# A change to a kernel

A Trainium2 kernel in raw Bass. Each change is traced through the code before it is run; then its result is given, and at the end why.

## The inputs

From the reference program:

~~~python
D_MODEL = 1024
BATCH = 1
SEQ = 256
DEPTH = 2
DEC_BATCH = 8
DEC_SEQ = 8
PAST_LEN = 1024
PAGE_SIZE = 128
N_A = DEPTH // 2
N_B = DEPTH - N_A
GLA_HEADS = 4
GLA_DK = D_MODEL // 2
GLA_DV = D_MODEL
GLA_DKH = GLA_DK // GLA_HEADS
GLA_DVH = GLA_DV // GLA_HEADS
GLA_GATE_RANK = 16
GLA_GATE_TAU = 16.0
GLA_CHUNK = 64
GLA_IN = 2 * GLA_DK + 2 * GLA_DV + GLA_GATE_RANK
FOX_HEADS = 8
FOX_HD = D_MODEL // FOX_HEADS
FOX_DIM = FOX_HEADS * FOX_HD
FOX_BLOCK_Q = 128
FOX_BF_MIN = 2.0
FOX_BF_MAX = 12.0
KV_OUT = 2 * FOX_DIM + FOX_HEADS
N_EXPERTS = 64
TOP_K = 8
N_GROUPS = 8
TOPK_GROUPS = 4
D_EXPERT = 256
D_SHARED = 256
ROUTED_SCALE = 2.5
EXPERT_BLOCK = 128
DEEPNORM_ALPHA = (2 * DEPTH) ** 0.25
DEEPNORM_BETA = (8 * DEPTH) ** -0.25
LN_EPS = 1e-5
RMS_EPS = 1e-6
kernel_name = 'yoco_gla_fox_moe_decoder_step'
~~~

The reference program's inputs, by name, type and shape:

~~~text
x_prompt: float32 [1, 256, 1024]
x_sample: float32 [8, 8, 1024]
c_prompt: float32 [1, 1024]
c_sample: float32 [8, 1024]
state_gla: float32 [1, 8, 4, 128, 256]
cache_k: float32 [80, 128, 8, 128]
cache_v: float32 [80, 128, 8, 128]
cache_logf: float32 [80, 128, 8]
page_table: int32 [8, 8]
gla_w_in: float32 [1, 1024, 3088]
gla_w_a2: float32 [1, 16, 512]
gla_b_a: float32 [1, 512]
gla_norm_g: float32 [1, 256]
gla_w_o: float32 [1, 1024, 1024]
kv_w_mod: float32 [1024, 2048]
kv_b_mod: float32 [2048]
kv_w: float32 [1024, 2056]
fox_b_f: float32 [8]
fox_w_q: float32 [1, 1024, 1024]
fox_w_o: float32 [1, 1024, 1024]
ada_w: float32 [2, 1024, 6144]
ada_b: float32 [2, 6144]
ln_g: float32 [2, 2, 1024]
ln_b: float32 [2, 2, 1024]
router_w: float32 [2, 1024, 64]
router_bias: float32 [2, 64]
exp_w_gate: float32 [2, 64, 1024, 256]
exp_w_up: float32 [2, 64, 1024, 256]
exp_w_down: float32 [2, 64, 256, 1024]
sh_w_gate: float32 [2, 1024, 256]
sh_w_up: float32 [2, 1024, 256]
sh_w_down: float32 [2, 256, 1024]
~~~

## The kernel

This version passes the check below. Parts that the changes do not touch are left out, as marked.

~~~python
from contextlib import ExitStack
import concourse.bass as bass
import numpy as np
from concourse import mybir
F32 = mybir.dt.float32
I32 = mybir.dt.int32
ALU = mybir.AluOpType
ACT = mybir.ActivationFunctionType
AX = mybir.AxisListType.X
ds = bass.ds
P = 128
D = 1024
KT = D // P
SEQ, DB, DT = 256, 8, 8
TOK = SEQ + DB * DT
# ... lines 16 to 20 left out
FH, HD = 8, 128
PAGES, PAGE = 8, 128
PAST = PAGES * PAGE
# ... lines 24 to 42 left out
class BankRing:
# ... lines 44 to 49 left out
    def bank(self, job):
# ... lines 51 to 55 left out
    def wait_full(self, eng, job):
        n, k = divmod(self.at[job], len(self.banks))
        eng.wait_ge(self.full[k], n + 1)
# ... lines 59 to 73 left out
        self.eng, self.sem, self.base, self.n = eng, sem, 0, 0
# ... lines 75 to 79 left out
    def run(self, ins):
        self.do(ins)
        self.settle()
class WeightRing:
    def __init__(self):
        self.pos, self.loads, self.owner, self.items = 0, [0] * UNITS, [None] * UNITS, {}
    def take(self, key, units, freed_by, loads=1):
# ... lines 87 to 97 left out
        self.items[key] = (u, self.loads[u], list(waits.values()))
# ... lines 99 to 112 left out
def hybrid_trunk_step(nc, W, O):
    ctx = ExitStack()
    sems = {}
    def sem(name):
        if name not in sems:
            sems[name] = ctx.enter_context(nc.semaphore(name))
        return sems[name]
# ... lines 120 to 125 left out
    with ctx:
# ... lines 127 to 142 left out
        ident = sb("ident", [P, P])
        ones = sb("ones", [P, P])
        upto = sb("upto", [P, P])
        before = sb("before", [P, P])
# ... lines 147 to 175 left out
        stat = sb("stat", [P, 64])
        psum = [ctx.enter_context(nc.psum_tensor(f"bank{i}", [P, 512], F32)) for i in range(8)]
# ... lines 178 to 247 left out
        kTp = carve(FH * SEQ, FH, SEQ)
        kTs = carve(FH * 64, FH, 64)
        qT = carve(FH * TOK, FH, TOK)
        vp = carve(2 * D, 2, D)
        kt_sb = carve(2 * PAST, 2, PAST)
# ... lines 253 to 260 left out
        lf_t = carve(3 * FH, 3, FH)
        lf_m = carve(3 * FH, 3, FH)
        f_s = carve(FH)
        nf_s = carve(FH)
# ... lines 265 to 272 stand in the diff
        def tile_rows(t):
            return TILES[t][1]
        def ring_pair(unit):
            return ring[:, unit:unit + 2, :].rearrange("p a (c n) -> p (a c) n", n=512)
        def state_of(t):
            return (upto64, same64, group64, 2) if t < ST else (upto8, same8, group8, 8)
        moe_pe = ["router_full"] * 3 + ["rank_full"] * 3
        moe_act = ["sigmoid_ready"] * 3 + ["sh_silu_ready"] * 3
        moe_dve = ["chosen", "chosen", "route_done", "chosen", "route_done", "route_done",
                   "over_ready", "tab2_ready", "index_ready", "diag_ready"]
        events = {
# ... lines 284 to 300 stand in the diff
            for n, e_name in enumerate(order):
                counts.setdefault(e_name, []).append(n + 1)
                owner_of[e_name] = s_name
        signalled = {s_name: 0 for s_name in events}
        def wait(eng, event, n):
            eng.wait_ge(sem(owner_of[event]), counts[event][n - 1])
        def signal(event):
            s_name = owner_of[event]
            assert events[s_name][signalled[s_name]] == event, (event, signalled[s_name])
            signalled[s_name] += 1
            return sem(s_name)
# ... lines 312 to 316 left out
        plan_jobs += [("kv", j, t) for j in range(4) for t in range(3)] + [("w_q", h) for h in range(FH)]
# ... lines 318 to 321 left out
        stages = ["gla", "gla_o", "moe0", "kv", "fox", "fox_o", "moe1"]
        turn_jobs = [("lf",)]
        for s in stages:
# ... lines 325 to 327 left out
            if s == "kv":
                turn_jobs += [("kT", j, t) for j in range(2) for t in range(3)]
        turn = BankRing(sem, "turn", [3, 4], turn_jobs)
        adas = BankRing(sem, "ada", [5, 6], range(ADA_N))
        def last_use(ring_of_banks, job):
            n, b = divmod(ring_of_banks.at[job], len(ring_of_banks.banks))
# ... lines 334 to 337 left out
        def plan():
# ... lines 339 to 359 left out
            for j in range(4):
                wr.take(("kv", j), 2, last_use(lin, ("kv", j, 2)))
# ... lines 362 to 380 left out
        mods = ["gla", "moe0", "kv", "fox", "moe1"]
# ... lines 382 to 502 left out
        def _(pool):
# ... lines 504 to 560 left out
            def dispatch(l):
                pool.wait_ge(sem("u_ready"), 3 * (stages.index(f"moe{l}") + 1))
# ... lines 563 to 645 left out
            pool.wait_ge(sem("u_ready"), 3 * (stages.index("fox") + 1))
# ... lines 647 to 651 left out
            for n in (2, 3):
                pool.wait_ge(sem(f"kv_out{n}"), 32)
# ... lines 654 to 679 left out
        def u_ready(eng, stage, t):
            eng.wait_ge(sem("u_ready"), 3 * SI[stage] + t + 1)
        @block.scalar
        def _(act):
# ... lines 684 to 710 left out
            def load_modulation(n, l, which):
                load_mod(n, mscale, f"scale_{which}", l, sem("mod_loaded"))
                load_mod(n, mshift, f"shift_{which}", l, sem("mod_loaded"))
# ... lines 714 to 718 left out
            def turned(stage):
                for t, (t0, r) in enumerate(TILES):
                    for half in range(2):
                        job = (stage, t, half)
                        turn.wait_full(act, job)
                        act.copy(uT[:, 4 * half:4 * half + 4, t0:t0 + r],
                                 psum[turn.bank(job)][:, :].rearrange("p (c n) -> p c n", c=4)[:, :, 0:r])\
                           .then_inc(turn.is_free(job), 1)
# ... lines 727 to 745 left out
            turn.wait_full(act, ("lf",))
            act.copy(lf_pages[:, 0, :].rearrange("p (j h b) -> p h b j", j=PAGES, h=FH),
                     psum[turn.bank(("lf",))][:, :].rearrange("p (h b j) -> p h b j", h=FH, b=DB))\
               .then_inc(turn.is_free(("lf",)), 1)
# ... lines 750 to 757 left out
            act.copy(alrT[:, :], psum[7][0:RANK, 0:TOK]).then_inc(signal("alrT_ready"), 1)
# ... lines 759 to 780 left out
            for t in range(3):
# ... lines 782 to 784 left out
                act.activation(z_neg[0:r, :], z_neg[0:r, :], ACT.Ln, bias=ones[0:r, 0:1]).then_inc(signal("z_log_ready"), 1)
            def load_state(b):
                if b >= 2:
                    wait(act, "sup_ready", b - 1)
# ... lines 789 to 792 left out
            for t in range(3):
# ... lines 794 to 799 left out
                act.activation(egT[:, :, 0:groups], psum[2][:, 0:GH * groups].rearrange("p (h g) -> p h g", h=GH),
                               ACT.Exp).then_inc(signal("e_ready"), 1)
                run.settle()
                wait(act, "end_gap_ready", t + 1)
                act.activation(e_end[0:r, :], e_end[0:r, :], ACT.Exp).then_inc(signal("e_end_ready"), 1)
# ... lines 805 to 815 left out
                act.copy(diag, src).then_inc(signal("qdT_ready"), 1)
                if t == ST:
                    for b in range(DB):
                        if b + 2 < DB:
                            load_state(b + 2)
                        wait(act, "sup_ready", b + 1)
# ... lines 822 to 833 left out
                act.activation(stat[0:r, 48:52], stat[0:r, 0:4], ACT.Sqrt, scale=1.0 / GV, bias=eps[0:r, 1:2])\
                   .then_inc(signal("rms_ready"), 1)
# ... lines 836 to 838 left out
            u_ready(act, "gla_o", 2)
            load_gate(0)
            load_modulation(1, 0, "m")
            turned("gla_o")
            std(0)
            def moe_front(l):
                stage = f"moe{l}"
                for t in range(3):
                    t0, r = TILES[t]
                    u_ready(act, stage, t)
                    act.dma_start(u_d[2 * t0:2 * (t0 + r), :].rearrange("(p a) n -> p a n", a=2),
                                  u[0:r, t, :].rearrange("p (a n) -> p a n", a=2)).then_inc(sem(f"u_stored{t}"), 16)
                turned(stage)
# ... lines 852 to 857 left out
                for t in range(3):
                    r = tile_rows(t)
                    lin.wait_full(act, ("sh_gu", l, t))
                    if t:
                        turn.wait_full(act, ("h_sh", l, t - 1))
                    act.activation(h_sh[0:r, :], psum[lin.bank(("sh_gu", l, t))][0:r, 0:FE], ACT.Silu)\
# ... lines 864 to 866 left out
                    turn.wait_full(act, ("h_sh", l, t))
                    act.copy(hT_sh[:, :, 0:r], psum[turn.bank(("h_sh", l, t))][:, 0:2 * P]
                             .rearrange("p (f n) -> p f n", f=2)[:, :, 0:r]).then_inc(turn.is_free(("h_sh", l, t)), 1)
# ... lines 870 to 872 left out
            def shared_down(l, t):
                r = tile_rows(t)
                for j in range(2):
                    job = ("sh_d", l, j, t)
                    lin.wait_full(act, job)
                    act.copy(ysh[0:r, t, j * 512:(j + 1) * 512], psum[lin.bank(job)][0:r, :]).then_inc(lin.is_free(job), 1)
            def experts(l):
                base = l * NE
                def y_out(e, s, n_stored):
# ... lines 882 to 884 left out
                    act.copy(y_sb[:, s, :], psum[3 + s][:, :]).then_inc(sem("y_ready"), 1)
                def one(e, s, i, first=False):
                    act.wait_ge(h_full, e + (base + 1))
                    act.activation(sil[:, s, :], psum[s][:, 0:P], ACT.Silu).then_inc(sem("sil_ready"), 1)
                    if not first:
# ... lines 890 to 895 left out
                for e in range(3):
                    one(e, e, 0, first=(e == 0))
# ... lines 898 to 919 left out
            def overflow(l):
                done = sem(f"act_over{l}")
                def body(j):
# ... lines 923 to 925 left out
                    act.copy(y_sb[:, 0, :], psum[3][:, :]).then_inc(done, 1)
# ... lines 927 to 930 left out
            def load_pairs(l):
                act.wait_ge(sem("pairs_stored"), l + 1)
                for n in range(6):
                    t, half = divmod(n, 2)
                    t0, r = TILES[t]
                    if n == 2 and l == 0:
                        load_modulation(2, 1, "kv")
# ... lines 938 to 950 left out
            before_overflow(0)
            experts(0)
            overflow(0)
# ... lines 954 to 961 stand in the diff
                if slot is None:
                    dst = vp[0:r, t, (j - 2) * 512:(j - 1) * 512]
                else:
                    if slot >= 4:
                        n_before = (slot - 4) // 4 + 1
                        act.wait_ge(sem(f"kv_out{slot % 4}"), 16 * n_before)
                        if slot - 4 < 6:
                            turn.wait_full(act, ("kT",) + KV_SLOTS[slot - 4][0])
                    dst = kv_rows[0:r, slot % 4, :]
                act.copy(dst, psum[lin.bank(job)][0:r, :]).then_inc(lin.is_free(job), 1)
                lin.wait_freed(act, job)
                out = O[("k" if j < 2 else "v") + ("_prompt" if t < ST else "_sample")]\
                    .rearrange("b t h d -> (b t) (h d)")
# ... lines 975 to 983 stand in the diff
            act.dma_start(O["logf_sample"].rearrange("b t h -> (b t) h"), lf[0:64, 2, :]).then_inc(sem("v_stored"), 16)
            wait(act, "f_ready", 1)
            act.dma_start(fq_d, f_s[0:64, :]).then_inc(sem("v_stored"), 16)
            for b in range(DB):
# ... lines 988 to 1013 stand in the diff
                act.wait_ge(kt_full, g * 8 + (2 * i + 1))
                if i >= 2:
                    act.wait_ge(sem("s_full"), g * 4 + (i - 1))
                act.copy(kt_sb[:, i % 2, 0:512], psum[0][:, :]).then_inc(sem("kt_act"), 1)
            def probs_turned(g):
                act.wait_ge(sem("pt_full"), g * 3 + 1)
                act.copy(pT[:, 0:4, :].rearrange("p a b -> p (a b)"), psum[5][:, :]).then_inc(sem("pt_act"), 1)
# ... lines 1021 to 1029 stand in the diff
                   .then_inc(sem("exp_ready"), 1)
            for s in range(2):
                fox_group(s, s, first=(s == 0))
            with act.Fori(1, DB) as b:
# ... lines 1034 to 1038 left out
            wait(act, "o_prompt_done", 2 * FH)
            for b in range(DB):
                act.dma_start(u[b * DT:(b + 1) * DT, ST, :].rearrange("p (k n) -> p k n", n=HD),
                              dram(og_d, b * 2 * P * HD, [[HD, DT], [32 * HD, FH], [1, HD]])).then_inc(sem("og_loaded"), 16)
            load_gate(2)
            load_modulation(4, 1, "m")
# ... lines 1045 to 1047 left out
            turned("fox_o")
# ... lines 1049 to 1063 left out
            for n in range(4):
                act.wait_ge(sem(f"kv_out{n}"), 32)
        @block.vector
        def _(dve):
            run = Steps(dve, sem("dve_step"))
            stt, tt, ts = dve.scalar_tensor_tensor, dve.tensor_tensor, dve.tensor_scalar
            def side(m, t):
                return m[0:tile_rows(t), 0 if t < ST else 1, :]
            def add_ada(n):
# ... lines 1073 to 1076 left out
                tt(ada_out[:, n % 4, :], psum[adas.bank(n)][:, 0:P], ada_bias[:, n % 4, :], ALU.add)\
# ... lines 1078 to 1080 left out
            def modulate_tile(n, t):
                r = tile_rows(t)
                dve.wait_ge(sem("mod_loaded"), 16 * 18 * (n + 1))
                run.run(stt(u[0:r, t, :], side(mscale, t), 1.0, x[0:r, t, :], ALU.add, ALU.mult))
                tt(u[0:r, t, :], u[0:r, t, :], side(mshift, t), ALU.add).then_inc(sem("u_ready"), 1)
            def modulate(n):
                for t in range(3):
                    modulate_tile(n, t)
            def norm_tile(n, t):
                r = tile_rows(t)
                xt = x[0:r, t, :]
                st, mv, rstd = stat[0:r, 32:44], stat[0:r, 44:46], stat[0:r, 46:47]
# ... lines 1093 to 1097 left out
                run.do(stt(xt, xt, mv[:, 0:1], ln[0:r, 0, :], ALU.subtract, ALU.mult))
                dve.wait_ge(sem("std_ready"), 3 * n + t + 1)
                run.run(dve.reciprocal(rstd, stat[0:r, 47:48]))
                stt(xt, xt, rstd, ln[0:r, 1, :], ALU.mult, ALU.add).then_inc(sem("ln_done"), 1)
            def residual(n, name, mod):
                dve.wait_ge(sem("gate_loaded"), 16 * 11 * (n + 1))
                for t in range(3):
                    r = tile_rows(t)
                    for j in range(2):
# ... lines 1107 to 1109 left out
                        stt(u[0:r, t, cols], side(mgate, t)[:, cols], 1.0, psum[lin.bank(job)][0:r, :],
                            ALU.add, ALU.mult).then_inc(lin.is_free(job), 1)
                    lin.wait_drained(dve, (name, 1, t))
                    run.run(stt(x[0:r, t, :], x[0:r, t, :], ALPHA, u[0:r, t, :], ALU.mult, ALU.add))
# ... lines 1114 to 1120 left out
            modulate(0)
# ... lines 1122 to 1128 left out
            for t in range(3):
# ... lines 1130 to 1133 left out
                stt(z_neg[0:r, :], z, -1.0, z, ALU.mult, ALU.min).then_inc(signal("z_neg_ready"), 1)
                wait(dve, "z_log_ready", t + 1)
                run.run(stt(z, z, 0.0, z_neg[0:r, :], ALU.min, ALU.subtract))
                ts(z, z, 1.0 / TAU, None, ALU.mult).then_inc(signal("la_ready"), 1)
            for t in range(3):
                r = tile_rows(t)
                mask, _, _, groups = state_of(t)
                wait(dve, "e_ready", t + 1)
                tt(e_end[0:r, :], psum[1][0:r, :], cum_sb[0:r, :], ALU.subtract).then_inc(signal("end_gap_ready"), 1)
                tt(q[0:r, t, :], q[0:r, t, :], e_cum[0:r, :], ALU.mult).then_inc(signal("qd_ready"), 1)
                tt(kd[0:r, :], k[0:r, t, :], kd[0:r, :], ALU.mult).then_inc(signal("kd_ready"), 1)
                wait(dve, "e_end_ready", t + 1)
                wait(dve, "kd_ready", t + 1)
                tt(k[0:r, t, :], k[0:r, t, :], e_end[0:r, :], ALU.mult).then_inc(signal("ke_ready"), 1)
# ... lines 1148 to 1151 left out
                tt(att[0:r, :, 0:r], psum[5][0:r, :].rearrange("p (h n) -> p h n", h=GH)[:, :, 0:r],
                   mask[0:r, 0:r].unsqueeze(1).to_broadcast([r, GH, r]), ALU.mult).then_inc(signal("att_ready"), 1)
# ... lines 1154 to 1168 left out
                else:
                    def own_keys(b):
                        if b >= 2:
                            wait(dve, "upd_full", 3 + b)
                        ts(kem[b % 2][0:r, :], k[0:r, t, :], group8[:, b:b + 1], None, ALU.mult)\
                            .then_inc(signal("kem_ready"), 1)
                    own_keys(0)
                    for b in range(DB):
# ... lines 1177 to 1183 left out
                        dve.nop().then_inc(signal("sup_ready"), 1)
                wait(dve, "rms_ready", t + 1)
# ... lines 1186 to 1190 left out
                tt(u[0:r, t, :], u[0:r, t, :], gs[0:r, t, :], ALU.mult).then_inc(sem("u_ready"), 1)
            residual(0, "gla_wo", 1)
            def choose(l, t):
# ... lines 1194 to 1222 left out
                ts(w, w, R[:, 5, 25:26], ROUTED, ALU.mult, ALU.mult).then_inc(signal("chosen"), 1)
            def place(l, t):
# ... lines 1225 to 1228 left out
                run.run(tt(pl, pl, sel[0:r, t, :], ALU.mult))
# ... lines 1230 to 1233 left out
                run.run(tt(e3, e3, wgt[0:r, t, :].unsqueeze(1).to_broadcast([r, TOPK, NE]), ALU.mult))
                run.run(dve.tensor_reduce(w8[0:r, t, :], e3, AX, ALU.add))
                ts(place_i[0:r, t, :], place8[0:r, t, :], 1.0, None, ALU.subtract).then_inc(signal("route_done"), 1)
            def moe_front(l):
# ... lines 1238 to 1244 left out
                for t in range(3):
                    r = tile_rows(t)
                    wait(dve, "sh_silu_ready", 3 * l + t + 1)
                    tt(h_sh[0:r, :], h_sh[0:r, :], psum[lin.bank(("sh_gu", l, t))][0:r, FE:2 * FE], ALU.mult)\
                        .then_inc(lin.is_free(("sh_gu", l, t)), 1)
                for b in range(1, BLOCKS):
                    run.do(ts(ov_row[:, (b - 1) * NE:b * NE], psum[7][0:1, NE:2 * NE], float(CAP * b), None, ALU.is_gt))
                run.settle()
                run.run(tt(ov_row, ov_row, ov_code[:, :], ALU.mult))
# ... lines 1254 to 1257 left out
                run.run(ts(ov_idx[0:1, :], ov_top[0:1, :], -1.0, 1000.0, ALU.mult, ALU.add))
                ts(ov_e[0:1, :], ov_idx[0:1, :], NE - 1, None, ALU.bitwise_and).then_inc(signal("over_ready"), 1)
# ... lines 1260 to 1266 left out
                turn.wait_full(dve, job)
                run.run(dve.tensor_copy(yidx, psum[turn.bank(job)][:, 0:BLOCKS * NE]))
                run.run(ts(xidx, yidx, 3, None, ALU.arith_shift_right))
                run.do(ts(xidx, xidx, 2.0, half_id[:, 0:1], ALU.mult, ALU.add))
                ts(yidx, yidx, 2.0, half_id[:, 0:1], ALU.mult, ALU.add).then_inc(turn.is_free(job), 1)
                run.settle()
                turn.wait_freed(dve, job)
                dve.nop().then_inc(signal("index_ready"), 1)
            def experts(l):
# ... lines 1276 to 1284 left out
                def one(e, s, first=False, fetch=True, turn_next=True):
# ... lines 1286 to 1288 left out
                    tt(hs[:, s, :], sil[:, s, :], psum[s][:, P:2 * P], ALU.mult).then_inc(sem("h_ready"), 1)
# ... lines 1290 to 1293 left out
                    if not first:
# ... lines 1295 to 1297 left out
                for t in range(3):
                    r = tile_rows(t)
                    run.do(tt(diag[t], ident[0:r, 0:r].unsqueeze(1).to_broadcast([r, TOPK, r]),
                              w8[0:r, t, :].unsqueeze(2).to_broadcast([r, TOPK, r]), ALU.mult))
# ... lines 1302 to 1304 left out
                for e in range(3):
                    one(e, e, first=(e == 0))
# ... lines 1307 to 1312 left out
            def overflow(l):
                wait(dve, "over_ready", l + 1)
                done = sem(f"over_dve{l}")
                def body(j):
# ... lines 1317 to 1319 left out
                    tt(hs[:, 0, :], sil[:, 0, :], psum[0][:, P:2 * P], ALU.mult).then_inc(done, 1)
# ... lines 1321 to 1323 left out
            def combine(l, mod=None):
                dve.wait_ge(sem("gate_loaded"), 16 * 11 * (2 * l + 2))
                for t in range(3):
# ... lines 1327 to 1329 left out
                    for j in range(TOPK):
                        ins = stt(y, y_pairs[0:r, 0, j, :], w8[0:r, t, j:j + 1], y, ALU.mult, ALU.add)
# ... lines 1332 to 1337 left out
                    tt(y, y, psum[lin.bank(job)][0:r, :], ALU.add).then_inc(lin.is_free(job), 1)
                    dve.wait_ge(sem("pairs_used"), 3 * l + t + 1)
                    lin.wait_freed(dve, job)
                    run.run(stt(u[0:r, t, :], side(mgate, t), 1.0, ysh[0:r, t, :], ALU.add, ALU.mult))
                    run.run(stt(x[0:r, t, :], x[0:r, t, :], ALPHA, u[0:r, t, :], ALU.mult, ALU.add))
                    norm_tile(2 * l + 1, t)
                    if mod is not None:
                        dve.wait_ge(sem("ln_done"), 3 * (2 * l + 1) + t + 1)
                        modulate_tile(mod, t)
            moe_front(0)
# ... lines 1348 to 1353 stand in the diff
                    job = ("kT", j, t)
                    turn.wait_full(dve, job)
                    src = psum[turn.bank(job)][:, :].rearrange("p (h n) -> p h n", h=4)[:, :, 0:r]
                    dst = kTp[:, 4 * j:4 * j + 4, t0:t0 + r] if t < ST else kTs[:, 4 * j:4 * j + 4, :]
                    dve.tensor_copy(dst, src).then_inc(turn.is_free(job), 1)
            turn.wait_drained(dve, ("kT", 1, 2))
            wait(dve, "lf_full", 1)
            run.do(dve.memset(lf[:, :, :], 0.0))
            run.do(dve.memset(lf_t[:, :, :], 0.0))
# ... lines 1363 to 1367 left out
            stt(lf_t[:, :, :], lf[:, :, :], -1.0, lf[:, :, :], ALU.mult, ALU.min).then_inc(signal("lf_neg_ready"), 1)
            wait(dve, "lf_log_ready", 1)
            stt(lf[:, :, :], lf[:, :, :], 0.0, lf_t[:, :, :], ALU.min, ALU.subtract).then_inc(signal("lf_ready"), 1)
            wait(dve, "f_full", 1)
            run.do(dve.tensor_copy(f_p[:, 0, :], psum[5][:, 64:64 + FH]))
            run.do(dve.tensor_copy(f_p[:, 1, :], psum[6][:, 64:64 + FH]))
            run.do(ts(nf_s[0:64, :], psum[7][0:64, 64:64 + FH], -1.0, None, ALU.mult))
            run.do(dve.tensor_copy(f_s[0:64, :], psum[7][0:64, 64:64 + FH]))
            run.settle()
# ... lines 1377 to 1406 stand in the diff
                run.do(dve.tensor_copy(qz[:, s, :, 0:DT], qT[:, 4 * s:4 * s + 4, ds(b * DT + SEQ, DT)]))
                dve.tensor_copy(kn[:, s, :, :], kTs[:, 4 * s:4 * s + 4, ds(b * DT, DT)]).then_inc(sem("kn_ready"), 1)
            def keys_turned(g, i):
                dve.wait_ge(kt_full, g * 8 + (2 * i + 2))
                if i >= 2:
                    dve.wait_ge(sem("s_full"), g * 4 + (i - 1))
                dve.tensor_copy(kt_sb[:, i % 2, 512:1024], psum[1][:, :]).then_inc(sem("kt_dve"), 1)
            def group_out(g, s):
                dve.wait_ge(fo_full, g + 1)
                run.run(dve.reciprocal(stat[:, 20 + s:21 + s], stat[:, 18 + s:19 + s]))
                ts(og[:, s, :], psum[7][:, 256:256 + HD], stat[:, 20 + s:21 + s], None, ALU.mult)\
# ... lines 1418 to 1420 left out
                run.do(dve.tensor_copy(pTn[0:DT, :], psum[7][0:DT, 0:P]))
                dve.tensor_copy(pT[:, 4:8, :].rearrange("p a b -> p (a b)"), psum[6][:, :]).then_inc(sem("pt_dve"), 1)
            def fox_group(g, b, s, stored, first=False):
# ... lines 1424 to 1437 stand in the diff
                run.do(stt(sc[:, 0:512], psum[2][:, :], fqc[:, ds(g, 1)], key_bias[s][:, 0:512], ALU.add, ALU.add))
                run.do(stt(sc[:, 512:1024], psum[3][:, :], fqc[:, ds(g, 1)], key_bias[s][:, 512:1024], ALU.add, ALU.add))
                stt(sc[:, PAST:], psum[4][:, 0:DT], fqc[:, ds(g, 1)], key_bias[s][:, PAST:], ALU.add, ALU.add)\
# ... lines 1441 to 1443 left out
                dve.tensor_reduce(stat[:, 16:17], sc, AX, ALU.max, negate=True).then_inc(sem("max_ready"), 1)
            fox_group(0, 0, 0, None, first=True)
# ... lines 1446 to 1458 left out
            wait(dve, "o_prompt_done", 2 * FH)
            for _ in range(2):
                dve.nop().then_inc(sem("u_ready"), 1)
            dve.wait_ge(sem("og_loaded"), 16 * DB)
            dve.nop().then_inc(sem("u_ready"), 1)
# ... lines 1464 to 1469 left out
        def _(pe):
            mm = pe.matmul
            def turn_stage(stage):
                for t, (t0, r) in enumerate(TILES):
                    u_ready(pe, stage, t)
                    for half in range(2):
                        job = (stage, t, half)
                        turn.wait_free(pe, job)
                        for i in range(4):
                            c = 4 * half + i
                            ins = pe.transpose(psum[turn.bank(job)][:, i * P:i * P + r],
                                               u[0:r, t, c:D:KT], ident[0:r, 0:r])
                        ins.then_inc(turn.is_full(job), 1)
                turn.wait_drained(pe, (stage, 2, 1))
            def product(job, t, unit):
                t0, r = TILES[t]
                lin.wait_free(pe, job)
                for c in range(KT):
                    ins = mm(psum[lin.bank(job)][0:r, :], uT[:, c, t0:t0 + r], ring_pair(unit)[:, c, :],
# ... lines 1489 to 1499 left out
            def ada(n):
                unit = weights_landed(pe, ("ada", n))
                adas.wait_free(pe, n)
                for c in range(KT):
                    for i in range(4):
                        ins = mm(psum[adas.bank(n)][32 * i:32 * i + 32, 0:P], cT[:, c, :],
# ... lines 1506 to 1510 left out
            for c in range(KT):
                ins = pe.transpose(psum[7][:, c * 16:c * 16 + 9], ln[0:9, 1, c:D:KT], ident[0:9, 0:9])
# ... lines 1513 to 1517 left out
            for h in range(FH):
                ins = pe.transpose(psum[turn.bank(("lf",))][:, h * 64:(h + 1) * 64], mgate[0:64, 0, h:D:FH],
                                   ident[0:64, 0:64])
            ins.then_inc(turn.is_full(("lf",)), 1)
            turn.wait_freed(pe, ("lf",))
            pe.wait_ge(sem("consts_ready"), 2)
            for n in range(2):
                lin.wait_free(pe, ("suf", n))
                for page in range(PAGES - 1, 4 * n - 1, -1):
                    width = min(512, (page + 1) * P - n * 512)
                    first = (PAGES - 1 - page) * P + n * 512
                    ins = mm(psum[lin.bank(("suf", n))][0:64, 0:width], lf_pages[:, 0, page * 64:(page + 1) * 64],
                             later[:, first:first + width], start=(page == PAGES - 1), stop=(page == 4 * n),
                             skip_group_check=True)
                ins.then_inc(lin.is_full(("suf", n)), 1)
            turn_stage("gla")
            pe.wait_ge(sem("small_loaded"), 16 * SMALL_LOADS)
            for c in range(KT):
                ins = mm(psum[7][0:RANK, 0:TOK], w_small[:, c, 0:RANK], uT[:, c, :], start=(c == 0), stop=(c == KT - 1))
# ... lines 1537 to 1545 left out
            for t, (t0, r) in enumerate(TILES):
                mm(psum[5 + t][0:r, :], alrT[:, t0:t0 + r], w_a2[:, :], start=True, stop=True)\
                    .then_inc(signal("z_full"), 1)
            lin.wait_drained(pe, ("w_in", 5, 2))
            for t, (t0, r) in enumerate(TILES):
                mask, same, group, groups = state_of(t)
                wait(pe, "la_ready", 3 if t == 0 else t + 1)
                if t:
                    u_ready(pe, "gla_o", t - 1)
                mm(psum[0][0:r, :], mask[0:r, 0:r], la[0:r, t, :], start=True, stop=True)
                mm(psum[1][0:r, :], same[0:r, 0:r], la[0:r, t, :], start=True, stop=True)
                for h in range(GH):
                    ins = mm(psum[2][:, h * groups:(h + 1) * groups], la[0:r, t, h * GK:(h + 1) * GK], group[0:r, :],
# ... lines 1559 to 1568 left out
                wait(pe, "qdT_ready", t + 1)
# ... lines 1570 to 1595 left out
                else:
                    for b in range(DB):
                        wait(pe, "kem_ready", b + 1)
# ... lines 1599 to 1604 left out
                        if b >= 2:
                            wait(pe, "sup_ready", b - 1)
                        for h in range(GH):
                            ins = update(h, kem[b % 2][0:64, h * GK:(h + 1) * GK], v[0:64, t, h * GV:(h + 1) * GV],
                                         bank=3 * (b % 2))
                        ins.then_inc(signal("upd_full"), 1)
            wait(pe, "sup_ready", DB)
            turn_stage("gla_o")
            projection("gla_wo")
            def moe_front(l):
# ... lines 1615 to 1635 left out
                for t, (t0, r) in enumerate(TILES):
                    lin.wait_freed(pe, ("sh_gu", l, t))
                    job = ("h_sh", l, t)
                    turn.wait_free(pe, job)
# ... lines 1640 to 1642 left out
                    ins.then_inc(turn.is_full(job), 1)
                    turn.wait_freed(pe, job)
# ... lines 1645 to 1653 left out
                turn.wait_free(pe, job)
# ... lines 1655 to 1657 left out
                ins.then_inc(turn.is_full(job), 1)
                turn.wait_drained(pe, job)
                lin.wait_drained(pe, ("sh_d", l, 1, 2))
            def turn_rows(s, event):
                for j in range(4):
                    ins = pe.transpose(psum[3 + s][:, j * P:(j + 1) * P], xg[:, s, j:512:4], ident[:, :])
                ins.then_inc(event, 1)
            def gate_up(s, gu, event):
                for kk in range(KT):
                    half, j = divmod(kk, 4)
                    for c in range(2):
                        ins = mm(psum[s][64 * c:64 * c + 64, 0:2 * P].rearrange("p (a n) -> p a n", a=2),
# ... lines 1670 to 1673 left out
            def turn_hidden(s, event):
                pe.transpose(psum[s][:, 2 * P:3 * P], hs[:, s, :], ident[:, :]).then_inc(event, 1)
            def down(s, w, event):
                for f in range(2):
                    for c in range(2):
                        ins = mm(psum[3 + s][64 * c:64 * c + 64, :], hT[:, s, 64 * f:64 * f + 64],
# ... lines 1680 to 1682 left out
            def experts(l):
# ... lines 1684 to 1691 left out
                def one(e, s, i, first=False, fresh=False, last=False):
# ... lines 1693 to 1700 left out
                    if not first:
# ... lines 1702 to 1710 left out
                for e in range(3):
                    one(e, e, 0, first=(e == 0), fresh=(e < 2))
# ... lines 1713 to 1719 left out
            def overflow(l):
                wait(pe, "over_ready", l + 1)
                done = sem(f"over_pe{l}")
                def body(j):
# ... lines 1724 to 1728 left out
                    for kk in range(KT):
                        half, jj = divmod(kk, 4)
                        for c in range(2):
                            for a, w in enumerate((ov_gate, ov_up)):
                                ins = mm(psum[0][64 * c:64 * c + 64, a * P:(a + 1) * P],
# ... lines 1734 to 1743 left out
            def combine(l):
                wait(pe, "diag_ready", l + 1)
                for t in range(3):
# ... lines 1747 to 1750 left out
                    for k_ in range(TOPK):
                        ins = mm(psum[lin.bank(job)][0:r, :], diag[t][:, k_, :], y_pairs[0:r, 1, k_, :],
# ... lines 1753 to 1758 left out
            turn_stage("kv")
            pe.wait_ge(sem("router_loaded"), 48)
            for t, (t0, r) in enumerate(TILES):
                for c in range(KT):
                    ins = mm(psum[5 + t][0:r, 0:FH], uT[:, c, t0:t0 + r], w_small[:, c, 0:FH],
                             start=(c == 0), stop=(c == KT - 1))
            ins.then_inc(signal("lf_full"), 1)
            def turn_new_keys(j, t):
                slot = (3 * j + t) % 4
                r = tile_rows(t)
                lin.wait_freed(pe, ("kv", j, t))
                job = ("kT", j, t)
                turn.wait_free(pe, job)
                for i in range(4):
                    ins = pe.transpose(psum[turn.bank(job)][:, i * P:i * P + r],
                                       kv_rows[0:r, slot, i * P:(i + 1) * P], ident[0:r, 0:r])
                ins.then_inc(turn.is_full(job), 1)
            for j in range(4):
                unit = weights_landed(pe, ("kv", j))
                for t in range(3):
                    product(("kv", j, t), t, unit)
# ... lines 1780 to 1785 stand in the diff
            mm(psum[6][:, 64:64 + FH], upto[:, :], lf[:, 1, :], start=False, stop=True)
            mm(psum[7][0:64, 64:64 + FH], upto8[:, :], lf[0:64, 2, :], start=True, stop=True).then_inc(signal("f_full"), 1)
            wait(pe, "f_ready", 1)
# ... lines 1789 to 1795 stand in the diff
                job = ("w_q", h)
                lin.wait_free(pe, job)
                for c in range(KT):
                    ins = mm(psum[lin.bank(job)][:, 0:TOK], ring_pair(unit)[:, c, i * P:(i + 1) * P], uT[:, c, :],
                             start=(c == 0), stop=(c == KT - 1))
                ins.then_inc(lin.is_full(job), 1)
            lin.wait_drained(pe, ("w_q", 7))
# ... lines 1803 to 1832 stand in the diff
            def turn_keys(g, i, s, b):
                if i == 0:
                    pe.wait_ge(unit_full[4 * s], (b * PAGES + k_loads[s]) * 16)
                for n in range(2):
                    if isinstance(g, bass.RuntimeValue) or g or i:
                        pe.wait_ge(sem(("kt_act", "kt_dve")[n]), g * 4 + i)
                    for a in range(4):
                        ins = pe.transpose(psum[n][:, a * P:(a + 1) * P],
                                           ring_pair(4 * s)[:, 4 * n + a, i * P:(i + 1) * P], ident[:, :])
                    ins.then_inc(kt_full, 1)
            def head_scores(g, i, s):
# ... lines 1844 to 1849 left out
                for n in range(2):
                    mm(psum[2 + n][32 * i:32 * i + 32, :], qz[:, s, i, :], kt_sb[:, i % 2, n * 512:(n + 1) * 512],
                       start=True, stop=True, tile_position=(0, 32 * i))
                mm(psum[4][32 * i:32 * i + 32, 0:DT], qz[:, s, i, :], kn[:, s, i, :], start=True, stop=True,
                   tile_position=(0, 32 * i)).then_inc(sem("s_full"), 1)
            def turn_probs(g):
                pe.wait_ge(sem("exp_ready"), g + 1)
                for n in range(2):
                    for a in range(4):
                        ins = pe.transpose(psum[5 + n][:, a * P:(a + 1) * P],
                                           sc[:, (4 * n + a) * P:(4 * n + a + 1) * P], ident[:, :])
                    ins.then_inc(sem("pt_full"), 1)
                if isinstance(g, bass.RuntimeValue) or g:
                    pe.wait_ge(sem("og_ready"), g)
                pe.transpose(psum[7][0:DT, 0:P], sc[:, PAST:CTX], ident[:, :]).then_inc(sem("pt_full"), 1)
            def values(g, s, b):
                pe.wait_ge(unit_full[4 * s + 2], (b * PAGES + v_loads[s]) * 16)
                pe.wait_ge(sem("pt_act"), g + 1)
                pe.wait_ge(sem("pt_dve"), g + 1)
                for a in range(PAGES):
                    for i in range(4):
                        mm(psum[7][32 * i:32 * i + 32, 256:256 + HD], pT[:, a, 32 * i:32 * i + 32],
                           ring_pair(4 * s + 2)[:, a, i * P:(i + 1) * P], start=(a == 0), stop=False,
                           tile_position=(0, 32 * i), skip_group_check=True)
                for i in range(4):
                    ins = mm(psum[7][32 * i:32 * i + 32, 256:256 + HD], pTn[0:DT, 32 * i:32 * i + 32],
                             vn[0:DT, s, i * P:(i + 1) * P], start=False, stop=True,
                             tile_position=(0, 32 * i), skip_group_check=True)
                ins.then_inc(fo_full, 1)
# ... lines 1879 to 1892 stand in the diff
            fox_group(1, 1, 0, 0)
            with pe.Fori(1, DB) as b:
                for s in range(2):
                    fox_group(b * 2 + s, s, b, b + (s - 1))
            turn_probs(2 * DB - 1)
            values(2 * DB - 1, 1, DB - 1)
            turn_stage("fox_o")
# ... lines 1900 to 1918 left out
~~~

## The check

Each version is built for the chip and then run in the instruction-level simulator with its race detector on. The run must end, and the outputs must be finite and agree with the reference within bounds. A version can fail by a data race, a semaphore race, a deadlock, NaN or inf, wrong values, a read of memory that it has not written, or a refusal by the build. The simulator fills memory that was never written with NaN and refuses most reads of bytes that still belong to an earlier tile. The race detector takes semaphore waits and drains, with what follows from them, as order. Queue order serves between TensorE's matmuls and transposes, except in the row-tile case below; on another engine it does not order a compute instruction's write after an earlier compute instruction's read, whatever the distance. It also counts as data races, when nothing orders them, two engines on one PSUM bank and 32-partition quadrant, reads included; two matmuls from different row tiles of one tiling mode into one bank and quadrant; and two Pool instructions in which different Q7 cores both read or both write the same 16 partitions, the cores being counted from each operand's start partition. A wait on an engine's compute instruction covers its earlier compute instructions. Most reads of SBUF or PSUM bytes last written under another tensor's name are refused, padding included.

## Change 1, to the kernel above

~~~diff
--- before.py
+++ after.py
@@ -265,8 +265,8 @@
         fqc = carve(2 * DB)
         fT = mgate[0:FH, 0, 0:SEQ]
         selneg = mgate[0:FH, 1, :].rearrange("p (h t) -> p h t", h=FH)
-        p_sc = kt_sb[:, 0, 0:512].rearrange("p (a b) -> p a b", a=2)
-        p_T = kt_sb[:, 1, 0:512].rearrange("p (a b c) -> p a b c", a=2, b=2)
+        p_sc = kt_sb[:, 0, :].rearrange("p (a b) -> p a b", a=4)
+        p_T = kt_sb[:, 1, :].rearrange("p (a b c) -> p a b c", a=4, b=2)
         key_bias = [m[:, :, :].rearrange("p a b -> p (a b)")[:, 0:CTX] for m in (mscale, mshift)]
         sc = ln[:, :, :].rearrange("p a b -> p (a b)")[:, 0:CTX]
         kv_rows = kt_sb[:, :, :].rearrange("p a (b n) -> p (a b) n", n=512)
@@ -284,17 +284,17 @@
             "pe_event": ["c_turned", "alr_full"] + ["z_full"] * 3
             + ["dec_full", "qdT_full", "kdT_full", "att_full", "upd_full", "o_full", "upd_full"] * 2
             + ["dec_full", "qdT_full", "kdT_full", "att_full"] + ["upd_full"] * (DB - 1) + ["o_full", "upd_full"]
-            + moe_pe + ["lf_full", "f_full", "fT_full", "ps_full"] + ["ps_full", "p_turned", "po_full"] * (2 * FH - 1)
-            + ["p_turned", "po_full"] + moe_pe,
+            + moe_pe + ["lf_full", "f_full", "fT_full"] + ["ps_full"] * 3 + ["p_turned"]
+            + ["ps_full", "p_turned", "po_full"] * (2 * FH - 3) + ["p_turned", "po_full"] * 2 + ["po_full"] + moe_pe,
             "act_event": ["c_silu", "cT_ready", "alrT_ready"] + ["z_log_ready"] * 3
-            + ["e_ready", "e_end_ready", "qdT_ready", "rms_ready"] * 3 + moe_act + ["lf_log_ready", "p_exp_ready"]
-            + ["p_exp_ready", "p_T_ready"] * (2 * FH - 1) + ["p_T_ready"] + moe_act,
+            + ["e_ready", "e_end_ready", "qdT_ready", "rms_ready"] * 3 + moe_act + ["lf_log_ready"] + ["p_exp_ready"] * 2
+            + ["p_exp_ready", "p_T_ready"] * (2 * FH - 2) + ["p_T_ready"] * 2 + moe_act,
             "dve_event": ["ada_added"] * ADA_N + ["z_neg_ready", "la_ready"] * 3
             + ["end_gap_ready", "qd_ready", "kd_ready", "ke_ready", "kdT_ready", "att_ready",
                "prompt_state_ready", "prompt_state_ready"] * 2
             + ["end_gap_ready", "qd_ready", "kd_ready", "ke_ready", "kdT_ready", "att_ready"]
-            + ["kem_ready"] + ["kem_ready", "sup_ready"] * (DB - 1) + ["sup_ready"] + moe_dve + ["lf_neg_ready", "lf_ready", "f_ready", "fT_ready", "p_max_ready"]
-            + ["p_max_ready", "o_prompt_done"] * (2 * FH - 1) + ["o_prompt_done"] + moe_dve,
+            + ["kem_ready"] + ["kem_ready", "sup_ready"] * (DB - 1) + ["sup_ready"] + moe_dve + ["lf_neg_ready", "lf_ready", "f_ready", "fT_ready"]
+            + ["p_max_ready"] * 3 + ["p_max_ready", "o_prompt_done"] * (2 * FH - 3) + ["o_prompt_done"] * 3 + moe_dve,
         }
         counts, owner_of = {}, {}
         for s_name, order in events.items():
@@ -954,8 +954,15 @@
             load_pairs(0)
             act.dma_start(w_small[:, :, 0:FH], W["kv_w"].rearrange("(p c) n -> p c n", c=KT)[:, :, 2 * D:2 * D + FH])\
                .then_inc(sem("router_loaded"), 16)
+            u_ready(act, "kv", 2)
+            load_modulation(3, 1, "a")
             turned("kv")
             for (j, t), slot in KV_SLOTS:
+                if (j, t) == (3, 0):
+                    wait(act, "lf_neg_ready", 1)
+                    run.run(act.activation(lf_t[:, :, :], lf_t[:, :, :], ACT.Exp))
+                    act.activation(lf_t[:, :, :], lf_t[:, :, :], ACT.Ln, bias=ones[:, 0:1])\
+                       .then_inc(signal("lf_log_ready"), 1)
                 t0, r = TILES[t]
                 job = ("kv", j, t)
                 lin.wait_full(act, job)
@@ -975,9 +982,7 @@
                 at = t0 if t < ST else 0
                 done = sem("v_stored") if slot is None else sem(f"kv_out{slot % 4}")
                 act.dma_start(out[at:at + r, (j % 2) * 512:(j % 2 + 1) * 512], dst).then_inc(done, 16)
-            wait(act, "lf_neg_ready", 1)
-            run.run(act.activation(lf_t[:, :, :], lf_t[:, :, :], ACT.Exp))
-            act.activation(lf_t[:, :, :], lf_t[:, :, :], ACT.Ln, bias=ones[:, 0:1]).then_inc(signal("lf_log_ready"), 1)
+            turned("fox")
             wait(act, "lf_ready", 1)
             for t in range(2):
                 act.dma_start(O["logf_prompt"][0, t * P:(t + 1) * P, :], lf[:, t, :]).then_inc(sem("v_stored"), 16)
@@ -988,26 +993,23 @@
                 act.dma_start(dram(bias_d, b * CTX + PAST, [[1, DT], [DB * CTX, FH]]), nf_s[b * DT:(b + 1) * DT, :],
                               allow_slow_non_contiguous=True)\
                    .then_inc(sem("bias_stored"), 16)
-            u_ready(act, "kv", 2)
-            load_modulation(3, 1, "a")
-            turned("fox")
             for h in range(FH):
                 lin.wait_full(act, ("w_q", h))
                 act.activation(qT[:, h, :], psum[lin.bank(("w_q", h))][:, 0:TOK], ACT.Copy, scale=HD ** -0.5)\
                    .then_inc(lin.is_free(("w_q", h)), 1)
-            for n in range(2 * FH + 1):
+            for n in range(2 * FH + 2):
                 if n < 2 * FH:
                     nk = P * (n % 2 + 1)
                     wait(act, "p_max_ready", n + 1)
-                    act.activation(p_sc[:, n % 2, 0:nk], p_sc[:, n % 2, 0:nk], ACT.Exp,
-                                   bias=stat[:, 8 + n % 2:9 + n % 2],
-                                   accum_out=stat[:, 10 + n % 2:11 + n % 2]).then_inc(signal("p_exp_ready"), 1)
-                if n >= 1:
-                    m = n - 1
+                    act.activation(p_sc[:, n % 4, 0:nk], p_sc[:, n % 4, 0:nk], ACT.Exp,
+                                   bias=stat[:, 52 + n % 4:53 + n % 4],
+                                   accum_out=stat[:, 56 + n % 4:57 + n % 4]).then_inc(signal("p_exp_ready"), 1)
+                if n >= 2:
+                    m = n - 2
                     wait(act, "p_turned", m + 1)
-                    if m >= 2:
-                        wait(act, "po_full", m - 1)
-                    act.copy(p_T[:, m % 2, 0:m % 2 + 1, :], psum[5 + m % 2][:, 0:P * (m % 2 + 1)]
+                    if m >= 4:
+                        wait(act, "po_full", m - 3)
+                    act.copy(p_T[:, m % 4, 0:m % 2 + 1, :], psum[5 + m % 2][:, 0:P * (m % 2 + 1)]
                              .rearrange("p (a n) -> p a n", n=P)).then_inc(signal("p_T_ready"), 1)
             wait(act, "po_full", 2 * FH)
             def keys_turned(g, i):
@@ -1021,9 +1023,9 @@
             def fox_group(g, s, first=False):
                 keys_turned(g, 0)
                 keys_turned(g, 1)
+                keys_turned(g, 2)
                 if not first:
                     probs_turned(g - 1)
-                keys_turned(g, 2)
                 keys_turned(g, 3)
                 act.wait_ge(sem("max_ready"), g + 1)
                 act.activation(sc, sc, ACT.Exp, bias=stat[:, 16:17], accum_out=stat[:, 18 + s:19 + s])\
@@ -1348,6 +1350,8 @@
             experts(0)
             overflow(0)
             combine(0, 2)
+            turn.wait_full(dve, ("kv", 2, 1))
+            modulate(3)
             for j in range(2):
                 for t in range(3):
                     t0, r = TILES[t]
@@ -1377,30 +1381,32 @@
             dve.nop().then_inc(signal("f_ready"), 1)
             wait(dve, "fT_full", 1)
             dve.tensor_copy(fT, psum[7][0:FH, 0:SEQ]).then_inc(signal("fT_ready"), 1)
-            modulate(3)
             dve.wait_ge(sem("consts_ready"), 2)
+            for n in range(4):
+                dve.wait_ge(sem(f"kv_out{n}"), 32)
             def p_out(m):
                 h, qt = divmod(m, 2)
                 wait(dve, "po_full", m + 1)
-                run.run(dve.reciprocal(stat[:, 12:13], stat[:, 10 + m % 2:11 + m % 2]))
-                ts(u[:, qt, h * HD:(h + 1) * HD], psum[7][:, 0:HD], stat[:, 12:13], None, ALU.mult)\
+                run.run(dve.reciprocal(stat[:, 60 + qt:61 + qt], stat[:, 56 + m % 4:57 + m % 4]))
+                ts(u[:, qt, h * HD:(h + 1) * HD], psum[(7, 4)[m % 2]][:, 0:HD], stat[:, 60 + qt:61 + qt], None, ALU.mult)\
                     .then_inc(signal("o_prompt_done"), 1)
             for n in range(2 * FH):
                 h, qt = divmod(n, 2)
                 wait(dve, "ps_full", n + 1)
-                if n >= 2:
-                    wait(dve, "p_turned", n - 1)
-                s, bank = p_sc[:, n % 2, :], psum[2 + n % 2]
+                if n >= 4:
+                    wait(dve, "p_turned", n - 3)
+                s, bank = p_sc[:, n % 4, :], psum[n % 4]
                 run.do(stt(s[:, qt * P:(qt + 1) * P], bank[:, qt * P:(qt + 1) * P], f_p[:, qt, h:h + 1], causal[:, :],
                            ALU.add, ALU.add))
                 if qt:
                     run.do(ts(s[:, 0:P], bank[:, 0:P], f_p[:, qt, h:h + 1], None, ALU.add))
                 run.settle()
-                dve.tensor_reduce(stat[:, 8 + n % 2:9 + n % 2], s[:, 0:P * (qt + 1)], AX, ALU.max, negate=True)\
+                dve.tensor_reduce(stat[:, 52 + n % 4:53 + n % 4], s[:, 0:P * (qt + 1)], AX, ALU.max, negate=True)\
                    .then_inc(signal("p_max_ready"), 1)
-                if n >= 1:
-                    p_out(n - 1)
-            p_out(2 * FH - 1)
+                if n >= 3:
+                    p_out(n - 3)
+            for m in range(2 * FH - 3, 2 * FH):
+                p_out(m)
             dve.wait_ge(sem("fox_cleared"), 1)
             dve.wait_ge(sem("fqc_loaded"), 128)
             def prepare(b, s):
@@ -1424,14 +1430,14 @@
                 prepare(b, s)
                 keys_turned(g, 0)
                 keys_turned(g, 1)
+                keys_turned(g, 2)
                 if not first:
                     probs_turned(g - 1)
-                keys_turned(g, 2)
+                keys_turned(g, 3)
                 if not first:
                     if stored is not None:
                         dve.wait_ge(sem(f"og_stored{1 - s}"), stored)
                     group_out(g - 1, 1 - s)
-                keys_turned(g, 3)
                 dve.wait_ge(sem("s_full"), g * 4 + 4)
                 dve.wait_ge(sem(f"fetched{s}"), b * 80 + 80)
                 run.run(tt(key_bias[s][:, PAST:], key_bias[s][:, PAST:], causal8[:, :], ALU.add))
@@ -1780,6 +1786,7 @@
                     n = 3 * j + t - 1
                     if 0 <= n < 6:
                         turn_new_keys(n // 3, n % 3)
+            turn_stage("fox")
             wait(pe, "lf_ready", 1)
             mm(psum[5][:, 64:64 + FH], upto[:, :], lf[:, 0, :], start=True, stop=True)
             mm(psum[6][:, 64:64 + FH], ones[:, :], lf[:, 0, :], start=True, stop=False)
@@ -1789,7 +1796,6 @@
             for t in range(2):
                 ins = pe.transpose(psum[7][0:FH, t * P:(t + 1) * P], f_p[:, t, :], ident[:, :])
             ins.then_inc(signal("fT_full"), 1)
-            turn_stage("fox")
             for h in range(FH):
                 j, i = divmod(h, 4)
                 unit = weights_landed(pe, ("w_q", j))
@@ -1803,30 +1809,35 @@
             wait(pe, "fT_ready", 1)
             pe.wait_ge(sem("fox_cleared"), 1)
             turn.wait_drained(pe, ("kT", 1, 2))
-            def p_rest(m):
+            def prompt_scores(n):
+                h, qt = divmod(n, 2)
+                nk = P * (qt + 1)
+                bank = psum[n % 4]
+                if n >= 4:
+                    wait(pe, "p_max_ready", n - 3)
+                mm(bank[:, 0:nk], qT[:, h, qt * P:(qt + 1) * P], kTp[:, h, 0:nk], start=True, stop=False)
+                mm(bank[:, 0:nk], selneg[:, h, :], fT[:, 0:nk], start=False, stop=True).then_inc(signal("ps_full"), 1)
+            def prompt_turn(m):
+                wait(pe, "p_exp_ready", m + 1)
+                for a in range(m % 2 + 1):
+                    ins = pe.transpose(psum[5 + m % 2][:, a * P:(a + 1) * P], p_sc[:, m % 4, a * P:(a + 1) * P], ident[:, :])
+                ins.then_inc(signal("p_turned"), 1)
+            def prompt_values(m):
                 h, qt = divmod(m, 2)
-                wait(pe, "p_exp_ready", m + 1)
+                wait(pe, "p_T_ready", m + 1)
+                if m >= 2:
+                    wait(pe, "o_prompt_done", m - 1)
                 for a in range(qt + 1):
-                    ins = pe.transpose(psum[5 + m % 2][:, a * P:(a + 1) * P], p_sc[:, m % 2, a * P:(a + 1) * P], ident[:, :])
-                ins.then_inc(signal("p_turned"), 1)
-                wait(pe, "p_T_ready", m + 1)
-                if m:
-                    wait(pe, "o_prompt_done", m)
-                for a in range(qt + 1):
-                    ins = mm(psum[7][:, 0:HD], p_T[:, m % 2, a, :], vp[:, a, h * HD:(h + 1) * HD],
+                    ins = mm(psum[(7, 4)[m % 2]][:, 0:HD], p_T[:, m % 4, a, :], vp[:, a, h * HD:(h + 1) * HD],
                              start=(a == 0), stop=(a == qt))
                 ins.then_inc(signal("po_full"), 1)
-            for n in range(2 * FH):
-                h, qt = divmod(n, 2)
-                nk = P * (qt + 1)
-                if n >= 2:
-                    wait(pe, "p_max_ready", n - 1)
-                mm(psum[2 + n % 2][:, 0:nk], qT[:, h, qt * P:(qt + 1) * P], kTp[:, h, 0:nk], start=True, stop=False)
-                mm(psum[2 + n % 2][:, 0:nk], selneg[:, h, :], fT[:, 0:nk], start=False, stop=True)\
-                    .then_inc(signal("ps_full"), 1)
-                if n >= 1:
-                    p_rest(n - 1)
-            p_rest(2 * FH - 1)
+            for n in range(2 * FH + 3):
+                if n < 2 * FH:
+                    prompt_scores(n)
+                if 2 <= n < 2 * FH + 2:
+                    prompt_turn(n - 2)
+                if n >= 3:
+                    prompt_values(n - 3)
             wait(pe, "o_prompt_done", 2 * FH)
             k_loads = [wr.items[("fox_k", s)][1] for s in range(2)]
             v_loads = [wr.items[("fox_v", s)][1] for s in range(2)]
@@ -1879,14 +1890,14 @@
             def fox_group(g, s, b, b0, first=False):
                 turn_keys(g, 0, s, b)
                 turn_keys(g, 1, s, b)
-                if not first:
-                    turn_probs(g - 1)
                 head_scores(g, 0, s)
                 turn_keys(g, 2, s, b)
                 if not first:
-                    values(g - 1, 1 - s, b0)
+                    turn_probs(g - 1)
                 head_scores(g, 1, s)
                 turn_keys(g, 3, s, b)
+                if not first:
+                    values(g - 1, 1 - s, b0)
                 head_scores(g, 2, s)
                 head_scores(g, 3, s)
             fox_group(0, 0, 0, 0, first=True)
~~~

### Trace

1. The hunks, in order.
 - `p_sc`, `p_T`: four slots of 256 in `kt_sb[:, 0, :]` and `kt_sb[:, 1, :]`, where there were two.
 - Event lists: new orders for `pe_event`, `act_event`, `dve_event`.
 - ACT: `load_modulation(3, 1, "a")` moves before `turned("kv")`; the Exp/Ln of `lf_t` moves into the KV loop at (3, 0); `turned("fox")` moves before `lf_ready`.
 - ACT prompt loop: depth two, `stat` columns 52–59.
 - ACT, DVE and PE `fox_group`: reordered.
 - DVE: `modulate(3)` moves before the kT copies, behind `turn.wait_full(dve, ("kv", 2, 1))`; waits on `kv_out0..3`; prompt loop three deep, `stat` 52–61, banks 0–3 for scores, 7 and 4 for output.
 - PE: `turn_stage("fox")` moves before `lf_ready`; the prompt loop is rewritten.

2. Slot shapes. `kt_sb` is carved as 2*PAST, so each half holds 1024 elements per partition. `p a b` with a=4 gives b=256. `p_T` with a=4, b=2 gives c=128, so `p_T[:, m % 4, 0:m % 2 + 1, :]` is [128, 1 or 2, 128], matching the PSUM view. Both legal.

3. `kv_rows` aliases all of `kt_sb` as four 512-wide slots. Slots 0 and 1 are the `p_sc` half, 2 and 3 the `p_T` half. Does a prompt write land while a KV store still reads? DVE now waits each `kv_out{n}` at 32. Sample V and the K rows use slots; `n_before = (slot - 4)//4 + 1`, and Pool and ACT elsewhere wait 32 per `kv_out`, so 32 is the final count (eight slots, two each). PE reads of `kv_rows` for kT end before DVE's `turn.wait_full` of the last kT. ACT writes `p_T` only after `p_turned`, after `p_exp`, after `p_max_ready`, after that DVE wait. Closed.

4. Event counts on `pe_event`. List after `fT_full`: ps×3, turned, then (ps, turned, po)×13, (turned, po)×2, po. Code order: n=0 ps; n=1 ps; n=2 ps, turn0; n=3 ps, turn1, val0; through n=15: ps, turn13, val12, which is 13 triples. n=16: turn14, val13; n=17: turn15, val14; n=18: val15. This matches; totals are ps 16, turned 16, po 16.

5. `act_event`: exp×2, then (exp, T)×14, T×2. Code: n=0, 1 exp; n=2..15 exp and T(m=n-2), 14 pairs; n=16, 17 T. Match. The `lf_log_ready` signal stays between `moe_act` and `p_exp_ready`. `dve_event`: max×3, (max, o)×13, o×3; code n=0..2 max, n=3..15 max and o, then m=13, 14, 15. Match. `lf_neg_ready`, `lf_ready`, `f_ready`, `fT_ready` keep order.

6. PE waits. `prompt_scores(4)` waits `p_max_ready` 1: bank 0 read by DVE at n=0, finished. Bank 0–3 before the loop: banks 3 and 4 belong to `turn`, and the DVE kT copies and ACT fox copies are the last users. `turn.wait_drained(pe, ("kT", 1, 2))` is kept, yet `turn` jobs for fox come after kT in `turn_jobs`? `stages` places "kv" first, then kT appended, then "fox". The issue order in PE is kv turn, kT, then `turn_stage("fox")`: the same as the list. `turn_stage` ends with `turn.wait_drained(pe, (stage, 2, 1))`, so banks 3 and 4 are clear. Banks 0–2 (with `lin` jobs ending in `w_q` 7) are drained by `lin.wait_drained(pe, ("w_q", 7))`.

7. Bank 4 for odd m: who else uses it? Only `turn`, drained. Value m writes bank 4 or 7 after `o_prompt_done` m-1, which is the count after p_out(m-2), the prior user of that bank. Bank 7 first held `fT` and the f columns; PE waited `fT_ready`, after the DVE copy. Turn banks 5, 6: transpose m into 5+m%2 must follow ACT's copy of m-2. At n, `prompt_turn(n-2)` precedes `prompt_values(n-3)`. Transpose m=2 occurs at n=4, and values(0) at n=3 waited `p_T_ready` 1. So copy m-2 is ordered before. Closed. `f_p` reads of banks 5, 6 precede `f_ready`.

8. `p_sc` slot reuse: DVE n=4 waits `p_turned` 1, so transpose 0 is done. `p_T` slot: ACT m=4 waits `po_full` 1. Stat 52+n%4: DVE writes n=4 after exp(0) done (via `p_turned` 1). Stat 56+n%4: ACT exp n=4 overwrites the sum of m=0, read by DVE's reciprocal in p_out(0). ACT exp 4 waits `p_max_ready` 5. DVE p_out(0) runs at n=3 before max 4, and `run.run` settles it. Closed. Stat 60+qt: written m=2 by reciprocal after the ts of m=0 read it, on the same queue. Is a write after an earlier read on DVE ordered? The check says queue order does not suffice. The ts of m=0 increments `o_prompt_done`; p_out(2) waits `po_full` 3, and values(2) waits `o_prompt_done` 1 on PE before issue. Thus ordered. Stat columns 48–52 are GLA's and `32:48` norm's: 48:52 is exclusive of 52, and the width is 64, so 52–61 are free in printed lines.

9. Deadlock run of the prompt loop. PE n=3: scores 3, turn1 needs exp 2, values 0 need T 1; ACT n=2 does exp2 (needs max 3) then T0 (`p_turned` 1). DVE n=0–2 need ps 1–3, all issued. DVE n=3 then p_out(0) needs `po_full` 1. PE n=4 scores need max 1. DVE n=4 needs ps 5 and `p_turned` 1. PE n=4 turn2 needs exp3, values1 needs T2; ACT n=3 exp3 needs max 4, issued before p_out(0). No cycle. End: values(15) waits o 14, p_out(13), in order.

10. KV phase. DVE waits `turn.wait_full(("kv", 2, 1))` so PE's kv transposes of `u` are complete before `modulate(3)` rewrites `u`. `load_modulation(3)` on ACT waits `u_ready("kv", 2)` so mscale is no longer read. Then `u` is rewritten after `combine(0, 2)`'s readers: PE transposes only in printed lines; the MoE `u_d` stores are earlier. `uT` though: ACT `turned("fox")` overwrites `uT`, and the readers are kv products and the lf matmuls. PE `turn_stage("fox")` follows all the kv products, and its full counts cover earlier PE instructions. Closed.

11. Does moving `modulate(3)` early alter `events`? `u_ready` is a plain semaphore incremented by DVE, in stage order kv then fox. The next u_ready +3 are the `o_prompt_done` nops. Pool waits `3*(index("fox")+1)` or similar; it passes earlier now. Its line 646 wait is for "fox" count 3*(4+1)=15, which this modulate(3) supplies. What does Pool do behind that wait? Lines 647 to 651 are left out, followed by the `kv_out2`, `kv_out3` waits. Filling `key_bias` overwrites mscale/mshift (aliased by `key_bias`), so the fox count likely guards those; the modulate reads are done by then. `selneg` and `fT` live in `mgate`: the fT copy by DVE is not moved. If Pool writes `selneg` there, `mgate` was last read by `combine(0)`, before. What else could that wait have covered? In the old order `modulate(3)` followed `fT`, so the wait also implied lf and the kT copies complete and `kv` products done. Buffers guarded only then would be `qz`, weight-alias ranges or `kn`. Those are not printed.

12. The aliasing arena: `carve` places kTp, kTs, qT, vp, kt_sb, lf, lf_t, sharing storage with earlier GLA or MoE buffers. Pool's `kv_out2` and `kv_out3` waits come after the fox wait and suggest that the block at 647–651 does not touch `kt_sb`. `fox_cleared` is waited by PE and DVE.

13. ACT order at (3, 0): `lf_neg_ready` needs DVE past modulate(3) and kT copies. DVE modulate(3) needs `mod_loaded` 16*18*4, issued by ACT before `turned("kv")`, and `wait_full(("kv",2,1))` from PE, whose turn ring needs ACT's `turned("kv")`. kT copies need PE kT transposes: `turn_new_keys(n)` issued after product n+1, so kT (1,2) n=5 comes after product index 6 (2,0). PE reaching there needs `lin` banks freed by ACT for earlier jobs. KV_SLOTS order is left out; the list seems to hold (j,t) with slot None for prompt V. If (3, 0) precedes samples or K rows in that list, K jobs must still come first since `lin` runs in job order. PE at product (3,0) has passed kT (1,2), and lf_full is before. ACT at (3,0) has freed up to (2,2). kT copies by DVE: the waits at `slot - 4 < 6` need kT full only. No cycle.

14. fox_group. PE: keys 0, 1, scores 0, keys 2, turn_probs(g-1), scores 1, keys 3, values(g-1). Keys 2 wait `kt_act`, `kt_dve` at g*4+2, i.e. copies 0 and 1. ACT keys_turned(2) needs `s_full` g*4+1, PE scores 0, before. Then ACT probs_turned waits pt_full g*3+1, PE issues it after keys 2; fine. Keys_turned(3) needs s_full g*4+2 and kt_full. PE keys 3 wait kt copies g*4+3: copy 2, issued before probs. DVE probs_turned precedes keys_turned(3); group_out needs fo_full, after keys 3. DVE keys_turned(3) comes before group_out and PE values come after keys 3. No cycle.

15. Sc hazard: DVE writes `sc` for g after s_full g*4+4, after turn_probs(g-1). Bank 7 columns: turn_probs(g-1) waits `og_ready` g-1; unchanged. The `pTn` copy in bank 7 by DVE precedes values, guarded by `pt_dve`. DVE's group_out reading bank 7 after fo_full; the next PE write waits og_ready. `pT[0:4]` by ACT for g-1 versus values(g-2): ACT's exp wait chains through `max_ready` g, after DVE's group_out of g-2. Closed.

16. Weighing. No printed line fails. The riskiest access is the early rewrite of `u` by `modulate(3)`, closed by `turn.wait_full(dve, ("kv", 2, 1))`; the residual doubt is Pool's hidden lines behind the now earlier fox wait. Forecast: a pass.

Verdict before the run: it passes the check (chance of passing: 70 in 100).

### Result

The version passed the check.

## Why change 1 passed

A near version failed with a data race:

~~~text
RaceCondition: Single-core race (core 0)
WRITE(stat) without proper synchronization with prior op READ(stat) which is DVE instruction #766, but this WRITE is only synchronized with DVE instructions through #765.
Prior Instruction I-4453 : DVE TensorScalarPtr wait:S[dve_step]>=295 out=[dt.float32@u_set+768:[[3072, 128], [1, 128]]] in=[dt.float32@bank7_set:[[512, 128], [1, 128]], dt.float32@stat_set+60:[[64, 128], [1, 1]]] op0=AluOpType.mult reverse0=False op1=AluOpType.bypass reverse1=False apply_transpose=False is_tensor_scalar_addr=False is_scalar_tensor_tensor=False is_tensor_tensor_scan=False negate_second_output=False  update:S[dve_event]++1
[cut]
~~~

From that version to this one:

~~~diff
--- before.py
+++ after.py
@@ -1388,6 +1388,6 @@
                 h, qt = divmod(m, 2)
                 wait(dve, "po_full", m + 1)
-                run.run(dve.reciprocal(stat[:, 60:61], stat[:, 56 + m % 4:57 + m % 4]))
-                ts(u[:, qt, h * HD:(h + 1) * HD], psum[(7, 4)[m % 2]][:, 0:HD], stat[:, 60:61], None, ALU.mult)\
+                run.run(dve.reciprocal(stat[:, 60 + qt:61 + qt], stat[:, 56 + m % 4:57 + m % 4]))
+                ts(u[:, qt, h * HD:(h + 1) * HD], psum[(7, 4)[m % 2]][:, 0:HD], stat[:, 60 + qt:61 + qt], None, ALU.mult)\
                     .then_inc(signal("o_prompt_done"), 1)
             for n in range(2 * FH):
~~~

The easiest place to break is the reciprocal scratch in `stat`. `p_out(m)` writes it, `ts` reads it as a scalar, and the next `p_out` may overwrite it. The check's rule, from its description, is that DVE queue order does not order a write after an earlier read.

This version alternates the column: `stat[:, 60 + qt:61 + qt]`. The reciprocal of m therefore overwrites only what `ts` of m-2 read. DVE waits `po_full` m+1, and `prompt_values(m)` first waits `o_prompt_done` m-1, which is that `ts`'s own increment.

The near version kept one column, `stat[:, 60:61]`, so the reader to cover was m-1, which that wait does not reach. In the message the read is `stat_set+60` with output `u_set+768`: head 6, qt 0, so m=12. The writer is likely the reciprocal of m=13, the first of the tail `for m in range(2 * FH - 3, 2 * FH)`. It waits `po_full` 14, whose chain gives `o_prompt_done` 12, the `ts` of m=11. That chain does not reach #766; #765 is probably the reciprocal of m=12, which `run.run` settles before its `ts`. Inside the loop the next scores and `run.settle()` stand between two `p_out` calls, which likely protected earlier m.

On a chip. No chip run of this version is shown, and a pass in the simulator leaves that open.

The trace in hindsight. The forecast was right. Step 8 decided it: it asked whether a write after an earlier read on DVE is ordered and closed it through `o_prompt_done`, and its numbers recount correctly (`po_full` 3, `o_prompt_done` 1).

Step 11 is false in "The next u_ready +3 are the `o_prompt_done` nops": two nops follow that wait, and the third follows `og_loaded`. Step 7's "Only `turn`" is too narrow for bank 4: `head_scores` writes `psum[4]`, behind PE's wait on `o_prompt_done` 2 * FH, and the earlier experts use `psum[3 + s]`. In step 14 the call is `probs_turned(g - 1)`, so in group g ACT waits `pt_full` (g - 1) * 3 + 1, not g*3+1; its conclusion stands.

Steps 11 and 12 lean on the left-out Pool lines and arena; step 6's `lin` banks and step 13's `KV_SLOTS` order are also unprinted. The pass settles, for the check, the doubt about Pool's earlier release and the alias doubts.

To carry over. When a deeper software pipeline on DVE reuses a scratch column, find the semaphore chain that covers the previous reader of that same column, especially in the tail, where no other settled work stands between iterations.
